# A change to a kernel

A Trainium2 kernel in raw Bass. Each change is traced through the code before it is run; then its result is given, and at the end why.

## The inputs

From the reference program:

~~~python
D_MODEL = 1024
BATCH = 1
SEQ = 256
DEPTH = 1
RET_HEADS = 8
RET_DK = 64
RET_DV = 128
RET_CHUNK = 128
ROPE_BASE = 10000.0
SB_HEADS = 8
SB_DH = 64
SB_BLOCK = 128
PEER_HEADS = 8
N_KEYS = 128
N_EXPERTS = N_KEYS * N_KEYS
PEER_TOPK = 16
PEER_DKEY = 256
PEER_CHUNK = 128
EPS = 1e-6
RET_QK = RET_HEADS * RET_DK
RET_V = RET_HEADS * RET_DV
SB_W = SB_HEADS * SB_DH
IN_SIZES = (RET_QK, RET_QK, RET_V, RET_V, SB_W, SB_W, SB_W, D_MODEL, D_MODEL)
IN_WIDTH = sum(IN_SIZES)
D_MIX = D_MODEL
ATTN_HEADS = 8
ATTN_HD = 64
ATTN_W = ATTN_HEADS * ATTN_HD
MOBA_BLOCK = 256
MOBA_TOPK = 3
Q_BLOCK = 128
REC_HEADS = 4
REC_DK = 128
REC_DV = 128
REC_W = REC_HEADS * REC_DK
REC_VW = REC_HEADS * REC_DV
REC_CHUNK = 64
PEER_NKEYS = 128
PEER_N = PEER_NKEYS * PEER_NKEYS
PEER_TOKEN_BLOCK = 128
NORM_EPS = 1e-6
IN_WIDTHS = [ATTN_W, ATTN_W, ATTN_W, REC_W, REC_W, REC_VW, REC_VW]
IN_COLS = sum(IN_WIDTHS)
IN_SPLITS = [int(c) for c in np.cumsum(IN_WIDTHS)[:-1]]
def setup_inputs(seed=0):
    out = dict(first_inputs(seed))
    for name, value in second_inputs(seed + 1).items():
        if name != "x":
            out[name + "_2"] = value
    return out
def setup_inputs(seed=0):
    import zlib
    import numpy as np
    out = dict(_drawn_inputs(seed))
    spreads = {}
    factors = {'ret_q_norm': 3.087,
     'ret_k_norm': 3.537,
     'ret_group_norm': 3.331,
     'sb_q_norm': 4.626,
     'sb_k_norm': 4.966,
     'rec_norm_g_2': 3.239,
     'norm2_g_2': 5.721}
    for name, (base, spread) in spreads.items():
        noise = np.random.default_rng([zlib.crc32(name.encode()), seed]).standard_normal(out[name].shape)
        drawn = base * np.exp(spread * noise) if base else spread * noise
        out[name] = __import__('jax').numpy.asarray(drawn.astype(out[name].dtype))
    for name, factor in factors.items():
        out[name] = (out[name] * factor).astype(out[name].dtype)
    return out
~~~

## The kernel

This version passes the check below. Parts that the changes do not touch are left out, as marked.

~~~python
from contextlib import ExitStack
import numpy as np
import concourse.bass as bass
from concourse import mybir
P = 128
F32 = mybir.dt.float32
F16 = mybir.dt.float16
F32R = mybir.dt.float32r
U32 = mybir.dt.uint32
ALU = mybir.AluOpType
ACT = mybir.ActivationFunctionType
AX = mybir.AxisListType
D = 1024
S = 256
TT = S // P
KC = D // P
EPS = 1e-6
HEADS = 8
HD = 64
RDV = 128
REC_H = 4
# ... lines 22 to 34 left out
IN1_SLOTS, IN2_SLOTS = slots_of(IN1), slots_of(IN2)
# ... lines 36 to 49 left out
ORDER = [("in1", HALVES * len(IN1_SLOTS)), ("ret", HALVES * 4), ("sb", 4), ("out1", HALVES * 4), ("q1", Q_TILES),
         ("u1", E_TILES), ("v1", E_TILES), ("in2", HALVES * len(IN2_SLOTS)), ("out2", HALVES * 4), ("q2", Q_TILES),
         ("u2", E_TILES), ("v2", E_TILES)]
FIRST, N_SLOTS = {}, 0
for _name, _n in ORDER:
    FIRST[_name] = N_SLOTS
    N_SLOTS += _n
assert all(FIRST[_k] % RING == 0 for _k in ("q1", "u1", "v1", "in2", "q2", "u2", "v2")) and N_SLOTS % RING == 0
# ... lines 58 to 64 left out
def schedule1():
    steps = []
    for s in range(len(IN1_SLOTS)):
        steps.append(("proj", s))
        for i in range(4):
            if s == HEADNORM[i]:
                steps.append(("headnorm", i))
            if s == HEADNORM[i] + (4 if i < 2 else 3):
                steps.append(("headT", i))
        if 8 <= s < 8 + HEADS:
            steps.append(("ret_scores", s - 8))
        if 9 <= s < 9 + HEADS:
            steps.append(("ret_values", s - 9))
        if 15 <= s < 15 + HEADS:
            steps.append(("sb_scores", s - 15))
        if 16 <= s < 16 + HEADS:
            steps.append(("sb_later", s - 16))
        if 17 <= s < 17 + HEADS:
            steps.append(("sb_values", s - 17))
# ... lines 84 to 117 stand in the diff
def block_program(nc, weights, const1, const2, gains, keys_in, x, out):
    with ExitStack() as ctx:
        def sb(name, shape, dt=F32):
            return ctx.enter_context(nc.sbuf_tensor(name, shape, dt))
        def over_at(name, base, at, shape, dt=F32):
            return nc.alloc_sbuf_tensor_at(name, shape, dt, offset=offset_of[base] + at)
        def sem(name):
            return ctx.enter_context(nc.semaphore(name))
# ... lines 126 to 134 left out
        hhi = sb("hhi", [P, KC, S], F32R)
# ... lines 136 to 141 left out
        stat = sb("stat", [P, 8, 16])
        eps = sb("eps", [P, 8])
# ... lines 144 to 151 left out
        scale = work[:, 5120:5376].rearrange("p (t c) -> p t c", t=TT)
# ... lines 153 to 213 left out
        raw2 = {}
# ... lines 215 to 220 left out
        ml, at = carve(at, 2, 384)
        mpT, at = carve(at, 2, 384)
        catT, at = carve(at, KC, S)
        cum, at = carve(at, REC_H, TT, P)
        kk, at = carve(at, REC_H, TT, P)
        dlt, at = carve(at, REC_H, TT, P)
# ... lines 227 to 232 left out
        ry, at = carve(at, TT, REC_H, P)
        rt, at = carve(at, TT, REC_H, P)
# ... lines 235 to 237 left out
        c2a = c2[:, 0:HEADS * 384].rearrange("p (h c) -> p h c", h=HEADS)
# ... lines 239 to 245 left out
        rgain = c2[:, o:o + 512].rearrange("p (h e) -> p h e", h=REC_H)
# ... lines 247 to 252 left out
        def mstat(h, k, t):
            return stat[:, 4, (h % 2) * 6 + 2 * k + t:(h % 2) * 6 + 2 * k + t + 1]
        def mstat2(h, k):
            return stat[:, 4, (h % 2) * 6 + 2 * k:(h % 2) * 6 + 2 * k + 2]
        def level(ap, l):
            h = 1 << (l - 1)
            if len(ap.shape) == 4:
                ap = ap.rearrange("p h t c -> p (h t c)")
            return ap.rearrange("p (n b) -> p n b", b=2 * h), h
# ... lines 262 to 266 left out
        slot_used = sem("slot_used")
        turn_in = sem("turn_in")
        const_in = sem("const_in")
        const2_in = sem("const2_in")
# ... lines 271 to 273 left out
        dve_step = sem("dve_step")
# ... lines 275 to 282 left out
        proj_copied = sem("proj_copied")
# ... lines 284 to 307 left out
        so_ready = sem("sb_out_ready")
        so_copied = sem("sb_out_copied")
        t_ready = sem("transposed")
        t_copied = sem("transposed_copied")
        ya_used = sem("branch_used")
        mix_ready = sem("mixed_ready")
        o_used = sem("out_proj_used")
# ... lines 315 to 320 stand in the diff
        m_out = sem("moba_out_ready")
        m_outc = sem("moba_out_copied")
        g_lbm = sem("rec_lb_max_ready")
        g_lbe = sem("rec_lb_exp_ready")
        g_f = sem("rec_forget_ready")
        g_log = sem("rec_log_ready")
        g_dlt = sem("rec_diff_ready")
        g_exp = sem("rec_exp_ready")
        g_qk = sem("rec_level_ready")
        g_s = sem("rec_scores_ready")
# ... lines 331 to 338 stand in the diff
        for b in (1, 2):
            peer.append({n: sem(f"peer{b}_{n}") for n in (
                "q_copied", "s_ready", "s_copied",
                "gelu_done", "sums_ready", "exp_ready", "sel_ready", "selT_ready", "rows_ready", "eq_ready", "hot_ready",
                "gates_ready", "gates_used", "shi_ready", "pair_ready", "acc_ready", "done")})
        fin_ready = sem("final_ready")
        fgain_in = sem("final_gain_in")
        block = ctx.enter_context(nc.Block())
        def part(k, u):
            w = D // NORM_PARTS[k]
            return slice(u * w, (u + 1) * w)
        def bank(i, a=0, b=512):
            return ps[:, i, a:b]
# ... lines 352 to 354 left out
        head_gain = bank(2, 0, 2 * HD).rearrange("p (i c) -> p i c", i=2)
        head_scale = bank(2, 2 * HD, 2 * HD + 16)
        turned_sin = [bank(i).rearrange("p (h c) -> p h c", c=HD) for i in (3, 6)]
        strict_ps = bank(7, 0, 384)
        Z_BANK = (0, 3)
# ... lines 360 to 397 left out
        def _(pe):
# ... lines 399 to 428 left out
            def natural(lhs, i, u, wait, halves=HALVES, left=None):
                for half in range(halves):
# ... lines 431 to 443 left out
                    mm.then_inc(slot_used, 1)
            def columns(i, u, wait, left=None):
                for half in range(HALVES):
# ... lines 447 to 458 left out
                    mm.then_inc(slot_used, 1)
# ... lines 460 to 462 left out
            def attention1():
                for what, i in schedule1():
# ... lines 465 to 478 left out
                    elif what == "ret_scores":
# ... lines 480 to 483 left out
                        q, kT = headsT1["rq"][rows(i), i // 2, :], headsT1["rk"][rows(i), i // 2, :]
                        pe.matmul(bank(3, 0, S), kT[:, 0:P], q, start=True, stop=True)
                        pe.matmul(bank(3, S, S + P), kT[:, P:S], q[:, P:S], start=True, stop=True).then_inc(rs_ready, 1)
                    elif what == "ret_values":
                        pe.wait_ge(rm_ready, i + 1)
                        if i == 0:
                            pe.wait_ge(proj_copied, 8)
# ... lines 491 to 497 left out
                    elif what == "sb_scores":
# ... lines 499 to 502 left out
                        q, kT = headsT1["sq"][rows(i), i // 2, :], headsT1["sk"][rows(i), i // 2, :]
                        z = Z_BANK[i % 2]
                        pe.matmul(bank(z, 0, S), kT[:, 0:P], q, start=True, stop=True)
                        pe.matmul(bank(z, S, S + P), kT[:, P:S], q[:, P:S], start=True, stop=True).then_inc(z_ready, 1)
# ... lines 507 to 517 left out
                    elif what == "sb_values":
                        pe.wait_ge(w_ready, i + 1)
                        if i == 0:
                            pe.wait_ge(proj_copied, 14)
                        if i >= 2:
                            pe.wait_ge(so_copied, i - 1)
                        w, v = sbt[:, i % 2, 5, :], raw1["sv"][:, :, i * HD:(i + 1) * HD]
# ... lines 525 to 531 left out
                pe.wait_ge(proj_copied, len(IN1_SLOTS))
                for u in range(4):
                    natural(H, FIRST["ret"] + HALVES * u, u, ya_used, left=LEFT["ret"] if u == 0 else None)
                pe.wait_ge(sb_left, 1)
                for u in range(4):
                    natural((sbhi, sblo), FIRST["sb"] + u, 4 + u, ya_used, 1)
                pe.wait_ge(mix_ready, 1)
                turn16(lambda t, c: mixed[:, t, c * P:(c + 1) * P], 1)
                for u in range(4):
# ... lines 541 to 547 stand in the diff
                            columns(FIRST["in2"] + HALVES * i, base + i, proj_copied, LEFT["in2"] if i == 0 else None)
                        else:
                            natural(H, FIRST["in2"] + HALVES * i, base + i, proj_copied)
# ... lines 551 to 563 stand in the diff
                        for c in range(3):
                            mm = pe.transpose(bank(1, c * P, (c + 1) * P), p[:, c * P:(c + 1) * P], ident[:, :])
                        mm.then_inc(m_T, 1)
                    elif what == "m_values":
                        pe.wait_ge(m_Tc, i + 1)
                        if i == 0:
                            pe.wait_ge(proj_copied, base + 10)
                        if i >= 2:
                            pe.wait_ge(m_outc, i - 1)
                        w, v = mpT[:, i % 2, :], raw2["va"][:, :, i * HD:(i + 1) * HD]
                        pe.matmul(ps[rows(i), 2, 0:S], v[:, 0, :], w[:, 0:S], start=True, stop=False,
                                  skip_group_check=True)
# ... lines 576 to 582 stand in the diff
                            for t in range(TT):
                                if i:
                                    pe.wait_ge(g_sc, TT * (i - 1) + t + 1)
                                for h in range(REC_H):
                                    mm = pe.matmul(bank(6 + t, h * P, (h + 1) * P), kl[:, h, t, :], ql[:, h, t, :],
                                                   start=True, stop=True)
                                mm.then_inc(g_s, 1)
                        else:
                            pe.wait_ge(g_sc, TT * 8 - 1)
                            for h in range(REC_H):
                                mm = pe.matmul(bank(6, h * P, (h + 1) * P), kl[:, h, 0, :], ql[:, h, 1, :],
                                               start=True, stop=True)
                            mm.then_inc(g_s, 1)
                    elif what == "rec_values":
                        pe.wait_ge(g_sx, 1)
                        pe.wait_ge(g_sc, TT * 8)
                        pe.wait_ge(proj_copied, base + 12)
                        ir = raw2["ir"]
                        for t in range(TT):
                            for h in range(REC_H):
                                mm = pe.matmul(bank(6 + t, h * P, (h + 1) * P), Ssum[:, t, h, :], ir[:, t, h * P:(h + 1) * P],
                                               start=True, stop=(t == 0))
                                if t:
# ... lines 606 to 612 stand in the diff
                            mm = pe.transpose(bank(6 + b, j * S + t * P, j * S + (t + 1) * P), ry[:, t, 2 * b + j, :],
                                              ident[:, :])
                    mm.then_inc(t_ready, 1)
                for u in range(4):
                    natural(H, FIRST["out2"] + HALVES * u, 4 + u, o_used, left=LEFT["cat"] if u == 0 else None)
            def experts(b, keys):
                n = peer[b]
                first_q, first_u, first_v = FIRST[f"q{b + 1}"], FIRST[f"u{b + 1}"], FIRST[f"v{b + 1}"]
                def tile(j, dst, left=None):
                    for kc in range(KC):
                        if left is not None and kc % 2 == 0:
                            pe.wait_ge(left_ready, left + kc // 2 + 1)
                        c = slice(kc * P, (kc + 1) * P)
                        mm = split_product(dst, (whi[:, j, c], wlo[:, j, c]), (hhi[:, kc, :], hlo[:, kc, :]),
                                           kc == 0, kc == KC - 1)
                    mm.then_inc(slot_used, 1)
                for h in range(HEADS + 1):
# ... lines 630 to 636 left out
                    if h:
# ... lines 638 to 641 left out
                        for t in range(TT):
                            for c in range(2):
                                kT = keys[:, c if b == 0 else 2 * g + c, :]
                                mm = pe.matmul(bank(6 + g % 2, (2 * t + c) * P, (2 * t + c + 1) * P),
                                               qT[:, g % 2, c, t * P:(t + 1) * P], kT, start=True, stop=True)
                        mm.then_inc(n["s_ready"], 1)
                def gates(k, base, c):
                    pe.wait_ge(n["hot_ready"], k * 2 + (base + c + 1))
                    if not (isinstance(k, int) and k * 2 + base + c < 2):
                        pe.wait_ge(n["gates_used"], k * 2 + (base + c - 1))
# ... lines 652 to 680 left out
                def v_round(k, first=False, last=False, gate_after=()):
                    for j in range(RING):
# ... lines 683 to 695 left out
                        mm.then_inc(slot_used, 1)
# ... lines 697 to 716 left out
        def _(eng):
            steps = [0]
            def settle(ins):
                steps[0] += 1
                ins.then_inc(act_step, 1)
                eng.wait_ge(act_step, steps[0])
            def square(k, t, u):
                c, at = part(k, u), t * NORM_PARTS[k] + u
                eng.activation(xs[:, t, c], xres[:, t, c], ACT.Square, accum_out=stat[:, 0, at:at + 1]).then_inc(nsq, 1)
            def roots(k, g):
                a, b = NORM_GROUPS[k][g]
                eng.wait_ge(nvar, NORM_AT[k] + g + 1)
                eng.activation(stat[:, 2, a:b], stat[:, 1, a:b], ACT.Sqrt).then_inc(nstd, 1)
            def norm(k, end):
                for g, (a, b) in enumerate(NORM_GROUPS[k]):
                    roots(k, g)
                    eng.wait_ge(nrec, NORM_AT[k] + g + 1)
                    for t in range(a, b):
                        eng.activation(scale[:, t, :], ident[:, :], ACT.Copy, scale=stat[:, 3, t:t + 1]).then_inc(nscale, 1)
# ... lines 736 to 743 left out
            def highs_to(end):
                for m in range(split[0], end):
                    eng.wait_ge(slot_in[m % RING], 16 * (m // RING + 1))
                    if m >= RING:
                        eng.wait_ge(slot_used, m - RING + 1)
                    eng.activation(whi[:, m % RING, :], ring[:, m % RING, :], ACT.Copy).then_inc(hi_ready[m % RING], 1)
# ... lines 750 to 766 left out
            def through(name, func, ready, done):
                eng.wait_ge(proj_copied, ready)
                eng.activation(raw1[name], raw1[name], func).then_inc(done, 1)
            def attention1():
                for what, i in schedule1():
                    if what == "proj":
# ... lines 773 to 775 left out
                        eng.wait_ge(slot_used, HALVES * (i + 1))
                        if name in squares1:
                            eng.activation(squares1[name][:, :, off:off + SC], out, ACT.Square).then_inc(hsq, 1)
                        eng.activation(raw1[name][:, :, off:off + SC], out, ACT.Copy).then_inc(proj_copied, 1)
# ... lines 780 to 783 left out
                    elif what == "headnorm":
                        eng.wait_ge(hsum, i + 1)
                        eng.activation(stat[:, 7, :], stat[:, 5, :], ACT.Sqrt, bias=eps[:, 0:1], scale=1.0 / HD).then_inc(hstd, 1)
                    elif what == "headT":
                        name = ("rq", "rk", "sq", "sk")[i]
                        for r in range(2):
                            eng.wait_ge(hTr, 2 * i + r + 1)
                            eng.activation(headsT1[name][:, 2 * r:2 * r + 2, :],
                                           bank((7, 1)[r]).rearrange("p (j c) -> p j c", j=2), ACT.Copy).then_inc(hTc, 1)
                    elif what == "ret_values":
                        eng.wait_ge(rv_ready, i + 1)
                        eng.activation(rety[:, :, i, :], bank(6, 0, S).rearrange("p (t c) -> p t c", t=TT), ACT.Copy)\
# ... lines 796 to 798 left out
                    elif what == "ret_norm" and i == 2:
                        eng.wait_ge(rg_var, 1)
                        eng.activation(stat[:, 4, :], stat[:, 5, :], ACT.Sqrt).then_inc(rg_std, 1)
                    elif what == "sb_scores":
# ... lines 803 to 806 left out
                        settle(eng.activation(b[:, 2, :], bank(Z_BANK[i % 2], 0, 384), ACT.Abs))
                        settle(eng.activation(b[:, 3, :], b[:, 2, :], ACT.Exp, scale=-1.0))
                        eng.activation(b[:, 4, :], b[:, 3, :], ACT.Ln, bias=1.0).then_inc(ln_ready, 1)
# ... lines 810 to 812 left out
                        eng.activation(b[:, 3, :], b[:, 2, :], ACT.Exp).then_inc(wexp_ready, 1)
                    elif what == "sb_values":
                        eng.wait_ge(so_ready, i + 1)
                        eng.activation(sbT[rows(i), i // 2, :], ps[rows(i), 2, 0:S], ACT.Copy).then_inc(so_copied, 1)
                turned(0)
                through("ga", ACT.Sigmoid, 22, ga_opened)
                through("gb", ACT.Sigmoid, 26, gb_opened)
# ... lines 820 to 825 stand in the diff
                eng.activation(lbs[:, 4:6, :], lbs[:, 2:4, :], ACT.Exp).then_inc(g_lbe, 1)
                for what, i in schedule2():
                    if what == "proj":
                        name, off = IN2_SLOTS[i]
                        u = base + i
                        eng.wait_ge(slot_used, FIRST["in2"] + HALVES * (i + 1))
                        dst = (colT[name][:, off // P:off // P + 2, :] if name in colT else raw2[name][:, :, off:off + SC])
                        eng.activation(dst, bank(4 + u % 2).rearrange("p (t c) -> p t c", t=2), FUNC.get(name, ACT.Copy))\
                           .then_inc(proj_copied, 1)
                        highs_to(FIRST["in2"] + HALVES * (i + 1) + RING)
                    elif what == "m_scores":
                        eng.wait_ge(m_max, i + 1)
                        for t in range(TT):
# ... lines 839 to 844 stand in the diff
                            eng.wait_ge(m_out, i - 1)
                        eng.activation(mpT[:, i % 2, :], bank(1, 0, 384), ACT.Copy).then_inc(m_Tc, 1)
                    elif what == "m_values":
                        eng.wait_ge(m_out, i + 1)
                        eng.activation(catT[rows(i), i // 2, :], ps[rows(i), 2, 0:S], ACT.Copy).then_inc(m_outc, 1)
                    elif what == "rec_prep":
                        eng.wait_ge(g_f, 1)
                        eng.activation(dlt.rearrange("p h t c -> p (h t c)"), colT["fr"].rearrange("p h c -> p (h c)"),
                                       ACT.Ln).then_inc(g_log, 1)
                    elif what == "rec_decay" and i:
                        eng.wait_ge(g_dlt, i)
                        if i < 8:
                            v, h = level(dlt, i)
                            eng.activation(v[:, :, h:], v[:, :, h:], ACT.Exp)
                            eng.activation(v[:, :, 0:h], v[:, :, 0:h], ACT.Exp, scale=-1.0).then_inc(g_exp, 1)
                        else:
                            eng.activation(dlt[:, :, 0, :], dlt[:, :, 0, :], ACT.Exp, scale=-1.0)
                            eng.activation(dlt[:, :, 1, :], cum[:, :, 1, :], ACT.Exp).then_inc(g_exp, 1)
                    elif what == "rec_level" and i == 8:
                        eng.wait_ge(g_s, TT * 8 + 1)
                        eng.activation(Sx.rearrange("p h c -> p (h c)"), bank(6), ACT.Copy).then_inc(g_sx, 1)
# ... lines 866 to 876 stand in the diff
                                   ACT.Copy).then_inc(t_copied, 1)
                highs_to(FIRST["out2"] + RING)
                residual_squares(1)
            def experts(b):
                n = peer[b]
                first_q, first_u, first_v = FIRST[f"q{b + 1}"], FIRST[f"u{b + 1}"], FIRST[f"v{b + 1}"]
                def high(m, j, k=0):
                    eng.wait_ge(slot_in[j], k * 16 + 16 * (m // RING + 1))
                    eng.wait_ge(slot_used, k * RING + (m - RING + 1))
                    eng.activation(whi[:, j, :], ring[:, j, :], ACT.Copy).then_inc(hi_ready[j], 1)
                for h in range(HEADS + 1):
                    if h < HEADS:
                        eng.wait_ge(slot_used, first_q + 2 * h + 2)
                        if h >= 2:
                            eng.wait_ge(n["s_ready"], h - 1)
                        eng.activation(qT[:, h % 2, :, :], bank(4 + h % 2).rearrange("p (c t) -> p c t", c=2), ACT.Copy)\
# ... lines 893 to 895 left out
                    if h:
                        eng.wait_ge(n["s_ready"], h)
                        eng.activation(scores_of(h - 1),
                                       bank(6 + (h - 1) % 2).rearrange("p (t c k) -> p t c k", t=TT, c=2), ACT.Copy)\
# ... lines 900 to 908 left out
                def left(p, j):
                    eng.activation(shi[:, j, :, :], act[:, bass.ds(p * 2, 2), :], ACT.Copy).then_inc(n["shi_ready"], 1)
# ... lines 911 to 928 left out
                eng.wait_ge(slot_used, first_u + E_TILES)
# ... lines 930 to 961 left out
            eng.dma_start(c2, const2).then_inc(const2_in, 16)
# ... lines 963 to 980 left out
        def _(eng):
            steps = [0]
            def tick(ins):
                steps[0] += 1
                ins.then_inc(dve_step, 1)
            def settle(ins):
                tick(ins)
                eng.wait_ge(dve_step, steps[0])
            def square(k, u):
                c, at = part(k, u), NORM_PARTS[k] + u
                tick(eng.scalar_tensor_tensor(xs[:, 1, c], xres[:, 1, c], 1.0, xres[:, 1, c], ALU.mult, ALU.mult,
                                              accum_out=stat[:, 0, at:at + 1]))
            def reciprocals(k, g):
                (a, b), n = NORM_GROUPS[k][g], NORM_PARTS[k]
                eng.wait_ge(nsq, SQUARES_AT[k] + (ACT_SQUARES[k] if b == TT else ACT_SQUARES[k] // 2))
                eng.wait_ge(dve_step, steps[0])
                sums = stat[:, 0, a * n:b * n]
                if n > 1:
                    settle(eng.tensor_reduce(stat[:, 1, a:b], sums.rearrange("p (t u) -> p t u", u=n), AX.X, ALU.add))
                    sums = stat[:, 1, a:b]
                eng.tensor_scalar(stat[:, 1, a:b], sums, 1.0 / D, EPS, ALU.mult, ALU.add).then_inc(nvar, 1)
                eng.wait_ge(nstd, NORM_AT[k] + g + 1)
                eng.reciprocal(stat[:, 3, a:b], stat[:, 2, a:b]).then_inc(nrec, 1)
            def norm(k):
                for g in range(len(NORM_GROUPS[k])):
                    reciprocals(k, g)
                for c in range(KC):
                    eng.wait_ge(n_hi, KC * k + c // 2 * 2 + 2)
                    last = eng.scalar_tensor_tensor(hlo[:, c, :], bank(c // 2, (c % 2) * S, (c % 2 + 1) * S),
                                                    gcol[:, k, c:c + 1], hhi[:, c, :].bitcast(F32), ALU.mult, ALU.subtract)
                    if c % 2:
                        last.then_inc(left_ready, 1)
            def rest(b, src):
                c = slice(2 * b, 2 * b + 2)
# ... lines 1015 to 1024 stand in the diff
                eng.wait_ge(left_ready, LEFT["in1"] + 4)
                for k in range(2):
                    tick(eng.tensor_tensor(rope_gain[:, k], rope[:, :, 2 * k:2 * k + 2, :],
                                           hgain[:, k:k + 1, :].unsqueeze(2).to_broadcast([P, TT, 2, HD]), ALU.mult))
                tick(eng.tensor_scalar(head_gain[:, 0], hgain[:, 2, :], HD ** -0.5, None, ALU.mult))
                tick(eng.tensor_copy(head_gain[:, 1], hgain[:, 3, :]))
                for what, i in schedule1():
                    if what == "proj" and i in DVE_SPLITS:
                        m = HALVES * i + 1 + RING
                        eng.wait_ge(slot_in[m % RING], 16 * (m // RING + 1))
                        eng.wait_ge(slot_used, m - RING + 1)
                        eng.tensor_copy(whi[:, m % RING, :], ring[:, m % RING, :]).then_inc(hi_ready[m % RING], 1)
                    elif what == "headnorm":
                        name = ("rq", "rk", "sq", "sk")[i]
                        X = tiles(raw1[name])
# ... lines 1040 to 1042 left out
                        eng.tensor_reduce(stat[:, 5, :], tiles(squares1[name]), AX.X, ALU.add).then_inc(hsum, 1)
                        eng.wait_ge(hstd, i + 1)
                        settle(eng.reciprocal(head_scale, stat[:, 7, :]))
                        eng.wait_ge(proj_copied, HEADNORM[i] + 1)
                        settle(eng.tensor_tensor(X, X, over(head_scale, HD), ALU.mult))
                        if i < 2:
                            X4, A4 = (v.rearrange("p (t h) c -> p t h c", t=TT) for v in (X, tiles(tmpA)))
                            cs, sn = (rope_gain[:, i, :, k:k + 1, :].to_broadcast([P, TT, HEADS, HD]) for k in range(2))
                            for t in range(TT):
                                tick(eng.tensor_tensor(turned_sin[t], X4[:, t], sn[:, t], ALU.mult))
                            settle(eng.tensor_tensor(A4, X4, cs, ALU.mult))
                            H2 = HD // 2
                            for t in range(TT):
                                x, a, s = X4[:, t], A4[:, t], turned_sin[t]
                                tick(eng.tensor_tensor(x[:, :, 0:H2], a[:, :, 0:H2], s[:, :, H2:HD], ALU.subtract))
                                last = eng.tensor_tensor(x[:, :, H2:HD], a[:, :, H2:HD], s[:, :, 0:H2], ALU.add)
# ... lines 1059 to 1068 left out
                    elif what == "ret_norm":
                        Y = rety.rearrange("p t h c -> p (t h) c")
                        A = xs.rearrange("p t (h c) -> p (t h) c", c=RDV)
# ... lines 1072 to 1076 left out
                        elif i == 1:
                            eng.wait_ge(dve_step, steps[0])
# ... lines 1079 to 1088 left out
                        else:
                            eng.wait_ge(dve_step, steps[0])
# ... lines 1091 to 1093 left out
                    elif what == "sb_scores":
# ... lines 1095 to 1100 left out
                        eng.wait_ge(dve_step, steps[0])
# ... lines 1102 to 1104 left out
                    elif what == "sb_later":
                        b = sbt[:, i % 2, :, :]
                        eng.wait_ge(later_ready, i + 1)
                        eng.wait_ge(dve_step, steps[0])
# ... lines 1109 to 1119 left out
                eng.wait_ge(proj_copied, len(IN1_SLOTS))
                for u in range(8):
# ... lines 1122 to 1124 left out
                    if u < 4:
                        eng.wait_ge(slot_used, FIRST["ret"] + HALVES * (u + 1))
                        eng.tensor_tensor(mixed[:, :, c], y, raw1["ga"][:, :, c], ALU.mult).then_inc(ya_used, 1)
                    else:
                        eng.wait_ge(slot_used, FIRST["sb"] + u - 4 + 1)
                        eng.tensor_tensor(tmpA[:, :, 0:SC], y, raw1["gb"][:, :, c], ALU.mult).then_inc(ya_used, 1)
                        eng.wait_ge(ya_used, u + 1)
                        last = eng.tensor_tensor(mixed[:, :, c], mixed[:, :, c], tmpA[:, :, 0:SC], ALU.add)
                        if u < 7:
                            settle(last)
                last.then_inc(mix_ready, 1)
                for b in range(4):
                    eng.wait_ge(t_copied, 4 + b + 1)
                    rest(b, turned(b))
                residual(0)
            def residual(k):
                for u in range(4):
                    c = slice(u * SC, (u + 1) * SC)
                    eng.wait_ge(slot_used, FIRST[f"out{k + 1}"] + HALVES * (u + 1))
                    eng.tensor_tensor(xres[:, :, c], xres[:, :, c], bank(4 + u % 2).rearrange("p (t c) -> p t c", t=TT),
                                      ALU.add).then_inc(o_used, 1)
                    eng.wait_ge(o_used, 4 * k + u + 1)
                    square(2 * k + 1, u)
            def attention2():
                base = len(IN1_SLOTS)
                eng.wait_ge(const2_in, 16)
                settle(eng.tensor_tensor(lbs[:, 0, :], lbl[:, 0, :], lbl[:, 1, :], ALU.max))
                tick(eng.tensor_tensor(lbs[:, 2, :], lbl[:, 0, :], lbs[:, 0, :], ALU.subtract))
                eng.tensor_tensor(lbs[:, 3, :], lbl[:, 1, :], lbs[:, 0, :], ALU.subtract).then_inc(g_lbm, 1)
                tick(eng.memset(qL, 0.0))
                tick(eng.memset(kL, 0.0))
                tick(eng.memset(Ssum, 0.0))
                eng.wait_ge(g_lbe, 1)
                settle(eng.tensor_tensor(lbs[:, 0, :], lbs[:, 4, :], lbs[:, 5, :], ALU.add))
                settle(eng.reciprocal(lbs[:, 1, :], lbs[:, 0, :]))
                settle(eng.tensor_tensor(lbs[:, 6, :], lbs[:, 4, :], lbs[:, 1, :], ALU.mult))
                settle(eng.tensor_scalar(lbs[:, 7, :], lbs[:, 6, :], -1.0, 1.0, ALU.mult, ALU.add))
                for what, i in schedule2():
                    if what == "m_scores":
                        l = ml[:, i % 2, :]
# ... lines 1165 to 1179 stand in the diff
                        for h in range(REC_H):
                            tick(eng.tensor_scalar(f[:, h, :], f[:, h, :], lbs[:, 7, h:h + 1], lbs[:, 6, h:h + 1],
                                                   ALU.mult, ALU.add))
                        eng.wait_ge(dve_step, steps[0])
                        eng.tensor_scalar(kk.rearrange("p h t c -> p (h t c)"), f.rearrange("p h c -> p (h c)"), -1.0, 1.0,
                                          ALU.mult, ALU.add).then_inc(g_f, 1)
                        eng.wait_ge(g_log, 1)
                        for h in range(REC_H):
                            for t in range(TT):
# ... lines 1189 to 1195 stand in the diff
                            eng.tensor_tensor(d, c, c[:, :, h - 1:h].to_broadcast([P, c.shape[1], 2 * h]), ALU.subtract)\
                               .then_inc(g_dlt, 1)
                        else:
                            eng.tensor_tensor(dlt[:, :, 0, :], cum[:, :, 0, :],
                                              cum[:, :, 0, P - 1:P].to_broadcast([P, REC_H, P]), ALU.subtract)\
                               .then_inc(g_dlt, 1)
                    elif what == "rec_take":
                        for t in range(TT):
                            eng.wait_ge(g_s, TT * i + t + 1)
                            m = lmask[:, i:i + 1, :].bitcast(U32).to_broadcast([P, REC_H, P])
                            eng.copy_predicated(Ssum[:, t, :, :], m, bank(6 + t).rearrange("p (h c) -> p h c", h=REC_H))\
                               .then_inc(g_sc, 1)
# ... lines 1208 to 1248 stand in the diff
                residual(1)
            def top16(ins, tmp, vals, ids):
                for s, v in zip(ins, vals):
                    tick(eng.max(v[:, 0:8], s))
                eng.wait_ge(dve_step, steps[0])
                for s, w, v, x in zip(ins, tmp, vals, ids):
                    tick(eng.max_index(x[:, 0:8], v[:, 0:8], s))
                    tick(eng.match_replace(w, v[:, 0:8], s, -3.0e38))
                eng.wait_ge(dve_step, steps[0])
                for w, v in zip(tmp, vals):
                    tick(eng.max(v[:, 8:16], w))
                eng.wait_ge(dve_step, steps[0])
                for w, v, x in zip(tmp, vals, ids):
                    tick(eng.max_index(x[:, 8:16], v[:, 8:16], w))
                eng.wait_ge(dve_step, steps[0])
            def experts(b):
                n = peer[b]
                first_v = FIRST[f"v{b + 1}"]
                for h in range(HEADS):
                    eng.wait_ge(n["s_copied"], h + 1)
                    for t in range(TT):
# ... lines 1270 to 1272 left out
                        last = eng.tensor_tensor(s.rearrange("p (a b) -> p a b", a=TOPK), over(val[:, 0, :], TOPK),
                                                 val[:, 1:2, :].to_broadcast([P, TOPK, TOPK]), ALU.add)
                        settle(last)
# ... lines 1276 to 1280 left out
                for t in range(TT):
                    tick(eng.tensor_scalar(posab[:, 0, :, :], pos[:, t, :, :], 4, None, ALU.logical_shift_right))
                    tick(eng.tensor_scalar(posab[:, 1, :, :], pos[:, t, :, :], TOPK - 1, None, ALU.bitwise_and))
                    tick(eng.tensor_copy(idxf[:, :, :, :], idx[:, t, :, :, :]))
                    eng.wait_ge(dve_step, steps[0])
# ... lines 1286 to 1301 left out
                eng.wait_ge(dve_step, steps[0])
# ... lines 1303 to 1313 left out
                def hot(k, c, base, half, j):
                    at = k * (2 * TOK) + c * TOK
                    eng.tensor_tensor(eq1[:, j], iota[:, half * HALF:(half + 1) * HALF].unsqueeze(1).to_broadcast([P, TOK, HALF]),
                                      over(row(0, at), HALF), ALU.is_equal).then_inc(n["eq_ready"], 1)
                    eng.tensor_tensor(hot2[:, j], iota[:, :].unsqueeze(1).to_broadcast([P, TOK, NKEY]), over(row(1, at), NKEY),
                                      ALU.is_equal)
                    eng.wait_ge(n["eq_ready"], k * 2 + (base + c + 1))
                    eng.tensor_tensor(hot1[:, j, 0], eq1[:, j], over(row(2, at), HALF), ALU.mult)
                    eng.tensor_tensor(hot1[:, j, 1], eq1[:, j], over(row(3, at), HALF), ALU.mult).then_inc(n["hot_ready"], 1)
                def apply(k, c, base, half, j):
                    eng.wait_ge(n["gates_ready"], k * 2 + (base + c + 1))
# ... lines 1325 to 1366 left out
                for a in range(4):
                    if a < 3:
                        eng.wait_ge(n["acc_ready"], a + 1)
                    else:
                        eng.wait_ge(slot_used, first_v + E_TILES)
# ... lines 1372 to 1470 left out
~~~

## The check

Each version is built for the chip and then run in the instruction-level simulator with its race detector on. The run must end, and the outputs must be finite and agree with the reference within bounds. A version can fail by a data race, a semaphore race, a deadlock, NaN or inf, wrong values, a read of memory that it has not written, or a refusal by the build. The simulator fills memory that was never written with NaN and refuses most reads of bytes that still belong to an earlier tile.

## Change 1, to the kernel above

~~~diff
--- before.py
+++ after.py
@@ -84,34 +84,37 @@
         if s in (18, 20, 22, 24):
             steps.append(("ret_norm", (s - 18) // 2))
     return steps
+SCORES_AT = (8, 9, 10, 11, 12, 12, 13, 13)
 def schedule2():
     steps = []
-    for s in range(8 + HEADS + 2):
-        level, head = s - 4, s - 8
+    for s in range(SCORES_AT[-1] + 3):
+        level = s - 4
+        def heads(late):
+            return [h for h in range(HEADS) if SCORES_AT[h] + late == s]
         if 0 <= level < 9:
             steps.append(("rec_decay", level))
         if 1 <= level < 9:
             steps.append(("rec_take", level - 1))
-        if 0 <= level < 9:
+        if 1 <= level < 9:
             steps.append(("rec_factors", level))
-        if 1 <= head <= HEADS:
-            steps.append(("m_norm", head - 1))
+        for h in heads(1):
+            steps.append(("m_norm", h))
         if s < len(IN2_SLOTS):
             steps.append(("proj", s))
         if s == 3:
             steps.append(("rec_prep", 0))
         if 0 <= level < 9:
             steps.append(("rec_level", level))
-        if 0 <= head < HEADS:
-            steps.append(("m_scores", head))
-        if 1 <= head <= HEADS:
-            steps.append(("m_turn", head - 1))
-        if 2 <= head:
-            steps.append(("m_values", head - 2))
+        for h in heads(0):
+            steps.append(("m_scores", h))
+        for h in heads(1):
+            steps.append(("m_turn", h))
+        for h in heads(2):
+            steps.append(("m_values", h))
         if level == 9:
             steps.append(("rec_values", 0))
         if level == 10:
-            steps.append(("rec_squares", 0))
+            steps.append(("rec_gate", 0))
         if level == 11:
             steps.append(("rec_norm", 0))
     return steps
@@ -315,6 +318,7 @@
         m_ready = sem("moba_scores_ready")
         m_max = sem("moba_max_ready")
         m_exp = sem("moba_exp_ready")
+        m_rec = sem("moba_reciprocal_ready")
         m_prob = sem("moba_probs_ready")
         m_T = sem("moba_transposed")
         m_Tc = sem("moba_transposed_copied")
@@ -331,8 +335,9 @@
         g_sc = sem("rec_scores_used")
         g_sx = sem("rec_cross_copied")
         g_y = sem("rec_values_ready")
-        g_yc = sem("rec_values_copied")
-        g_var = sem("rec_var_ready")
+        g_sq = sem("rec_squares_ready")
+        g_sum = sem("rec_sums_ready")
+        c_hi = sem("heads_highs_ready")
         g_std = sem("rec_std_ready")
         g_out = sem("rec_gated_ready")
         peer = []
@@ -541,7 +546,6 @@
                     natural(H, FIRST["out1"] + HALVES * u, u, o_used, left=LEFT["mix"] if u == 0 else None)
             def attention2():
                 base = len(IN1_SLOTS)
-                pe.wait_ge(const2_in, 16)
                 for what, i in schedule2():
                     if what == "proj":
                         if IN2_SLOTS[i][0] in colT:
@@ -551,13 +555,14 @@
                     elif what == "m_scores":
                         if i == 0:
                             pe.wait_ge(proj_copied, base + 8)
-                        else:
-                            pe.wait_ge(m_max, i)
+                        elif i >= 2:
+                            pe.wait_ge(m_max, i - 1)
                         q, kT = colT["qa"][rows(i), i // 2, :], colT["ka"][rows(i), i // 2, :]
-                        pe.matmul(bank(0, 0, P), q[:, 0:P], kT[:, 0:P], start=True, stop=True)
-                        pe.matmul(bank(0, P, P + S), q[:, P:S], kT, start=True, stop=True).then_inc(m_ready, 1)
+                        z = Z_BANK[i % 2]
+                        pe.matmul(bank(z, 0, P), q[:, 0:P], kT[:, 0:P], start=True, stop=True)
+                        pe.matmul(bank(z, P, P + S), q[:, P:S], kT, start=True, stop=True).then_inc(m_ready, 1)
                     elif what == "m_turn":
-                        pe.wait_ge(m_prob, i + 1)
+                        pe.wait_ge(m_prob, TT * (i + 1))
                         if i:
                             pe.wait_ge(m_Tc, i)
                         p = ml[:, i % 2, :]
@@ -576,7 +581,10 @@
                         pe.matmul(ps[rows(i), 2, P:S], v[:, 1, :], w[:, S:S + P], start=False, stop=True,
                                   skip_group_check=True).then_inc(m_out, 1)
                     elif what == "rec_level":
-                        pe.wait_ge(g_qk, i + 1)
+                        if i:
+                            pe.wait_ge(g_qk, i)
+                        else:
+                            pe.wait_ge(g_f, 1)
                         kl, ql = ((kk, colT["qr"].rearrange("p h (t c) -> p h t c", t=TT)) if i == 0 else (kL2, qL2) if i % 2
                                   else (kL, qL))
                         if i < 8:
@@ -606,7 +614,7 @@
                                     mm = pe.matmul(bank(6 + t, h * P, (h + 1) * P), Sx[:, h, :], ir[:, 0, h * P:(h + 1) * P],
                                                    start=False, stop=True)
                             mm.then_inc(g_y, 1)
-                pe.wait_ge(g_out, 1)
+                pe.wait_ge(g_out, TT * REC_H)
                 for b in range(2):
                     for j in range(2):
                         for t in range(TT):
@@ -820,6 +828,10 @@
                 highs_to(FIRST["out1"] + RING)
                 turned(1)
                 residual_squares(0)
+            def heads_high(b):
+                eng.wait_ge(slot_used, FIRST["out2"])
+                eng.wait_ge(m_outc, 4 * b + 4)
+                eng.activation(hhi[:, 2 * b:2 * b + 2, :], catT[:, 2 * b:2 * b + 2, :], ACT.Copy).then_inc(c_hi, 1)
             def attention2():
                 base = len(IN1_SLOTS)
                 eng.wait_ge(g_lbm, 1)
@@ -839,6 +851,11 @@
                             c = slice(0, P) if t == 0 else slice(P, P + S)
                             eng.activation(ml[:, i % 2, c], ml[:, i % 2, c], ACT.Exp, bias=mstat(i, 0, t),
                                            accum_out=mstat(i, 1, t)).then_inc(m_exp, 1)
+                    elif what == "m_norm":
+                        eng.wait_ge(m_rec, i + 1)
+                        for t in range(TT):
+                            c = slice(0, P) if t == 0 else slice(P, P + S)
+                            eng.activation(ml[:, i % 2, c], ml[:, i % 2, c], ACT.Copy, scale=mstat(i, 2, t)).then_inc(m_prob, 1)
                     elif what == "m_turn":
                         eng.wait_ge(m_T, i + 1)
                         if i >= 2:
@@ -866,11 +883,15 @@
                     elif what == "rec_values":
                         for t in range(TT):
                             eng.wait_ge(g_y, t + 1)
-                            eng.activation(ry[:, t, :, :].rearrange("p h c -> p (h c)"), bank(6 + t), ACT.Copy)\
-                               .then_inc(g_yc, 1)
+                            eng.activation(rt[:, t, :, :].rearrange("p h c -> p (h c)"), bank(6 + t), ACT.Square)\
+                               .then_inc(g_sq, 1)
+                    elif what == "rec_gate":
+                        heads_high(0)
                     elif what == "rec_norm":
-                        eng.wait_ge(g_var, 1)
-                        eng.activation(stat[:, 7, 0:8], stat[:, 6, 0:8], ACT.Sqrt).then_inc(g_std, 1)
+                        eng.wait_ge(g_sum, 1)
+                        eng.activation(stat[:, 7, 0:8], stat[:, 5, 0:8], ACT.Sqrt, bias=eps[:, 0:1], scale=1.0 / P)\
+                           .then_inc(g_std, 1)
+                heads_high(1)
                 for b in range(2):
                     eng.wait_ge(t_ready, 8 + b + 1)
                     eng.activation(hhi[:, 4 + 2 * b:6 + 2 * b, :], bank(6 + b).rearrange("p (j c) -> p j c", j=2),
@@ -1015,10 +1036,6 @@
                 eng.tensor_tensor(hlo[:, c, :], src, hhi[:, c, :].bitcast(F32), ALU.subtract).then_inc(left_ready, 1)
             def turned(i):
                 return bank(i).rearrange("p (j c) -> p j c", j=2)
-            def split_left(b, src):
-                c = slice(2 * b, 2 * b + 2)
-                settle(eng.tensor_copy(hhi[:, c, :], src[:, c, :]))
-                rest(b, src[:, c, :])
             def over(ap, n):
                 return ap.unsqueeze(2).to_broadcast([P, ap.shape[1], n])
             def attention1():
@@ -1165,15 +1182,12 @@
                         eng.wait_ge(m_ready, i + 1)
                         if i >= 2:
                             eng.wait_ge(m_T, i - 1)
-                        settle(eng.scalar_tensor_tensor(l, bank(0, 0, 384), HD ** -0.5, c2a[:, i, :], ALU.mult, ALU.add))
+                        settle(eng.scalar_tensor_tensor(l, bank(Z_BANK[i % 2], 0, 384), HD ** -0.5, c2a[:, i, :], ALU.mult, ALU.add))
                         eng.tensor_reduce(mstat(i, 0, 0), l[:, 0:P], AX.X, ALU.max, negate=True)
                         eng.tensor_reduce(mstat(i, 0, 1), l[:, P:P + S], AX.X, ALU.max, negate=True).then_inc(m_max, 1)
                     elif what == "m_norm":
-                        l = ml[:, i % 2, :]
                         eng.wait_ge(m_exp, TT * (i + 1))
-                        settle(eng.reciprocal(mstat2(i, 2), mstat2(i, 1)))
-                        eng.tensor_scalar(l[:, 0:P], l[:, 0:P], mstat(i, 2, 0), None, ALU.mult)
-                        eng.tensor_scalar(l[:, P:P + S], l[:, P:P + S], mstat(i, 2, 1), None, ALU.mult).then_inc(m_prob, 1)
+                        eng.reciprocal(mstat2(i, 2), mstat2(i, 1)).then_inc(m_rec, 1)
                     elif what == "rec_prep":
                         f = colT["fr"]
                         eng.wait_ge(proj_copied, base + 4)
@@ -1189,7 +1203,8 @@
                                 tick(eng.tensor_tensor_scan(cum[:, h, t, :], ones2, dlt[:, h, t, :], 0.0, ALU.mult, ALU.add))
                         eng.wait_ge(dve_step, steps[0])
                     elif what == "rec_decay" and i:
-                        eng.wait_ge(g_qk, i)
+                        if i >= 2:
+                            eng.wait_ge(g_qk, i - 1)
                         if i < 8:
                             d, h = level(dlt, i)
                             c = level(cum, i)[0]
@@ -1208,41 +1223,37 @@
                     elif what == "rec_factors":
                         q = colT["qr"].rearrange("p h (t c) -> p h t c", t=TT)
                         ql, kl = (qL2, kL2) if i % 2 else (qL, kL)
-                        if i == 0:
-                            eng.wait_ge(g_f, 1)
-                            eng.nop().then_inc(g_qk, 1)
+                        eng.wait_ge(g_exp, i)
+                        if i >= 2:
+                            eng.wait_ge(g_s, TT * (i - 1))
+                        if i < 8:
+                            d, h = level(dlt, i)
+                            eng.tensor_tensor(level(ql, i)[0][:, :, h:], d[:, :, h:], level(q, i)[0][:, :, h:], ALU.mult)
+                            eng.tensor_tensor(level(kl, i)[0][:, :, 0:h], d[:, :, 0:h], level(kk, i)[0][:, :, 0:h], ALU.mult)\
+                               .then_inc(g_qk, 1)
                         else:
-                            eng.wait_ge(g_exp, i)
-                            if i >= 2:
-                                eng.wait_ge(g_s, TT * (i - 1))
-                            if i < 8:
-                                d, h = level(dlt, i)
-                                eng.tensor_tensor(level(ql, i)[0][:, :, h:], d[:, :, h:], level(q, i)[0][:, :, h:], ALU.mult)
-                                eng.tensor_tensor(level(kl, i)[0][:, :, 0:h], d[:, :, 0:h], level(kk, i)[0][:, :, 0:h], ALU.mult)\
-                                   .then_inc(g_qk, 1)
-                            else:
-                                eng.tensor_tensor(ql[:, :, 1, :], dlt[:, :, 1, :], q[:, :, 1, :], ALU.mult)
-                                eng.tensor_tensor(kl[:, :, 0, :], dlt[:, :, 0, :], kk[:, :, 0, :], ALU.mult).then_inc(g_qk, 1)
-                    elif what == "rec_squares":
-                        Y = ry.rearrange("p t h c -> p (t h) c")
-                        A = rt.rearrange("p t h c -> p (t h) c")
-                        eng.wait_ge(g_yc, TT)
-                        settle(eng.tensor_tensor(A, Y, Y, ALU.mult))
-                        settle(eng.tensor_reduce(stat[:, 5, 0:8], A, AX.X, ALU.add))
-                        eng.tensor_scalar(stat[:, 6, 0:8], stat[:, 5, 0:8], 1.0 / P, EPS, ALU.mult, ALU.add).then_inc(g_var, 1)
+                            eng.tensor_tensor(ql[:, :, 1, :], dlt[:, :, 1, :], q[:, :, 1, :], ALU.mult)
+                            eng.tensor_tensor(kl[:, :, 0, :], dlt[:, :, 0, :], kk[:, :, 0, :], ALU.mult).then_inc(g_qk, 1)
+                    elif what == "rec_values":
+                        eng.wait_ge(g_sq, TT)
+                        eng.tensor_reduce(stat[:, 5, 0:8], rt.rearrange("p t h c -> p (t h) c"), AX.X, ALU.add).then_inc(g_sum, 1)
+                    elif what == "rec_gate":
+                        eng.wait_ge(proj_copied, base + len(IN2_SLOTS))
+                        gr = raw2["gr"].rearrange("p t (h c) -> p t h c", c=P)
+                        for t in range(TT):
+                            tick(eng.tensor_tensor(gr[:, t], gr[:, t], rgain, ALU.mult))
+                        eng.wait_ge(c_hi, 1)
+                        rest(0, catT[:, 0:2, :])
                     elif what == "rec_norm":
                         eng.wait_ge(g_std, 1)
-                        settle(eng.reciprocal(stat[:, 5, 0:8], stat[:, 7, 0:8]))
-                        settle(eng.tensor_tensor(Y, Y, over(stat[:, 5, 0:8], P), ALU.mult))
+                        settle(eng.reciprocal(stat[:, 6, 0:8], stat[:, 7, 0:8]))
                         for t in range(TT):
-                            tick(eng.tensor_tensor(ry[:, t], ry[:, t], rgain, ALU.mult))
-                        eng.wait_ge(dve_step, steps[0])
-                        eng.wait_ge(proj_copied, base + len(IN2_SLOTS))
-                        eng.tensor_tensor(Y, Y, raw2["gr"].rearrange("p t (h c) -> p (t h) c", c=P), ALU.mult)\
-                           .then_inc(g_out, 1)
-                eng.wait_ge(m_outc, HEADS)
-                for b in range(2):
-                    split_left(b, catT)
+                            for h in range(REC_H):
+                                eng.scalar_tensor_tensor(ry[:, t, h, :], bank(6 + t, h * P, (h + 1) * P),
+                                                         stat[:, 6, t * REC_H + h:t * REC_H + h + 1], gr[:, t, h, :],
+                                                         ALU.mult, ALU.mult).then_inc(g_out, 1)
+                eng.wait_ge(c_hi, 2)
+                rest(1, catT[:, 2:4, :])
                 for b in range(2, 4):
                     eng.wait_ge(t_copied, 8 + b - 1)
                     rest(b, turned(4 + b))
~~~

### Trace

**1. The diff, hunk by hunk.**
- `schedule2`: heads are placed by `SCORES_AT`, with two heads in s=12 and two in s=13. `rec_factors 0` is dropped and `rec_squares` becomes `rec_gate`.
- Semaphores: `m_rec`, `g_sq`, `g_sum`, `c_hi` are added; `g_yc`, `g_var` are gone.
- PE: the `const2_in` wait is removed; `m_scores` alternates banks 0 and 3; `m_turn` waits for `TT * (i + 1)` on `m_prob`; `rec_level` waits for `g_f` or `g_qk`; the final `g_out` wait is 8.
- ACT: `heads_high` writes `hhi` chunks 0 to 3. A new `m_norm` scales `ml`. `rec_values` squares banks 6 and 7 into `rt`. The square root takes a bias and scale.
- DVE: `split_left` goes; `m_scores` reads `Z_BANK`; `m_norm` is only a reciprocal. `rec_decay` and `rec_factors` are renumbered. `rec_gate` multiplies `gr` by `rgain`; `rec_norm` reads PSUM and writes `ry`.

**2. Schedule by hand.** The range is `SCORES_AT[-1] + 3` = 16, so s = 0..15 and level reaches 11. `rec_norm` (s=15) is therefore emitted. The tail of the schedule for the MoBA parts, in emission order:
- s=11: norm 2, scores 3, turn 2, values 1.
- s=12: norm 3, scores 4, scores 5, turn 3, values 2.
- s=13: norm 4, norm 5, scores 6, scores 7, turn 4, turn 5, values 3, rec_values.
- s=14: norm 6, norm 7, turn 6, turn 7, values 4, values 5, rec_gate.
- s=15: values 6, values 7, rec_norm.

Each head appears once per kind, in ascending order, so counts of the form i+1 remain the right shape. Three engines walk this same list, each taking its own branch.

**3. Early recurrence steps.** For `rec_level 0`, PE waits on `g_f` ≥ 1, which the write of `kk` increments. The removed `nop` waited for the same value. DVE in `rec_prep` passes `proj_copied` at base+4 before it. The lines that fix which slots hold `qr` are left out, but the removed path offered no later `qr` wait than this one. For `rec_factors 1`, `g_qk` becomes 1 and PE at level 1 asks 1; level 8 asks 8, and 8 increments exist. `rec_decay 2` waits for `g_qk` ≥ 1, hence factors 1 have read `dlt`. `rec_decay 1` has no such reader before it, and the scans are settled by `eng.wait_ge(dve_step, steps[0])`. The renumbering agrees.

**4. The removed `const2_in` wait on PE.** Do the printed PE branches of `attention2` read `c2`? Among what they read are `colT`, `kk`, `kL`, `ml`, `mpT`, `Ssum`, `Sx`, `ir`, `ry`, `ident`; none of them reads `c2`. DVE keeps `eng.wait_ge(const2_in, 16)` for its own reads. Nothing printed needs the wait on PE.

**5. Score banks.** PE at head i ≥ 2 waits for `m_max` ≥ i-1, the last reduce of head i-2, which comes after the settled read of `bank(Z_BANK[i % 2], 0, 384)`. For head 2 that is `m_max` ≥ 1, head 0 on bank 0. For head 7 it is `m_max` ≥ 6, head 5 on bank 3. The width is 384 fp32, 1536 bytes, inside one 2 KiB bank. Reuse is ordered.

**6. The new ACT `m_norm`.** The chain is exp, `m_exp`, the DVE wait `TT * (i + 1)`, reciprocal, `m_rec`, then the ACT copies. The in-place reread of `ml` on ACT is thus ordered through DVE, and `m_prob` rises by 2 per head, matching PE's wait. The scale is a [P,1] SBUF operand, which the activation accepts.

**7. Step 12, the first pair.** DVE scores 5 has `eng.wait_ge(m_T, i - 1)`, so `m_T` ≥ 4, the transpose of head 3. PE emits turn 3 after scores 4 and 5. Can PE get there? Scores 4 needs `m_max` ≥ 3 and scores 5 needs ≥ 4; heads 0 to 3 gave 4 by s=11. Turn 3 needs `m_prob` ≥ 8 from ACT norm 3, which leads s=12, and `m_Tc` ≥ 3 from ACT turn 2 in s=11. So `m_T` becomes 4 while ACT stands in scores 5 on `m_max` ≥ 6. DVE proceeds, ACT is released, and turn 3 copies. This step gets through because only one head turns here.

**8. Step 13, the second pair.** At entry, with s=12 completed: `m_max` = 6, `m_T` = 4, `m_Tc` = 4, `m_prob` = 8. Norms 4 and 5 raise `m_prob` to 12.
- PE: scores 6 (`m_max` ≥ 5) and scores 7 (≥ 6) pass. Turn 4 needs `m_prob` ≥ 10 and `m_Tc` ≥ 4, both met, so `m_T` = 5.
- DVE: scores 6 asks `m_T` ≥ 5, met, so `m_max` = 7.
- ACT: scores 6 asks `m_max` ≥ 7, met, and its exps run.
- DVE: scores 7 asks `m_ready` ≥ 8, met, and `m_T` ≥ 7-1 = 6. That value is head 5's transpose.
- PE: turn 5 has `if i: pe.wait_ge(m_Tc, i)`, so `m_Tc` ≥ 5. That value is ACT's copy of head 4, `ACT.Copy).then_inc(m_Tc, 1)` in ACT turn 4.
- ACT: turn 4 stands after scores 7 in the list, because `for h in heads(0)` precedes `for h in heads(1)`. ACT scores 7 does `eng.wait_ge(m_max, i + 1)`, so `m_max` ≥ 8, which only DVE scores 7 gives.

Question: is there another route to any of the three? `m_max` rises once per DVE head, `m_T` once per PE turn, `m_Tc` once per ACT turn, all in printed lines. ACT executes its waits in program order and cannot pass to turn 4. The cycle is DVE scores 7 → PE turn 5 → ACT turn 4 → ACT scores 7 → DVE scores 7. None of it depends on timing.

**9. Does the old spacing explain why this is new?** With one head per step, DVE's `m_T` ≥ i-1 asked for a turn one step earlier, already past on every engine. The pair in s=13 makes heads 6 and 7 require turns 4 and 5, both emitted later in the same step, and the single bank 1 for transposes forces the ACT copy between them.

**10. Later hunks, briefly.** `rec_values` squares banks 6 and 7 into `rt`; `rec_norm` multiplies one PSUM operand with an SBUF one, and `g_out` reaches 8. The lines placing `rt`, `ry`, and `catT` are printed as separate carvings. These DVE and ACT parts lie after the stop and are not reached.

**11. Weighing.** No race was established in the steps before s=13. The cycle in step 8 is certain on every schedule. The forecast is that DVE, PE and ACT stop with `m_max` = 7, `m_T` = 5, `m_Tc` = 4, and the run ends as a deadlock.

Verdict before the run: it deadlocks (chance of passing: 3 in 100).

### Result

The version deadlocked.

~~~text
DeadlockException: Deadlock detected!
simulate(): machine quiescent with 31 timeline(s) still parked — deadlock:
  core 0 I-10408: parked on SemWait { wait: SyncWait { sync_type: semaphore, id: 108, ant_name: Some("lo_ready0"), wait_mode: sem_ge_reg, wait_value: None, wait_reg: Some("SP_SP___fori_66_i_snap_69") }, receive_overhead_ns: 0 }
  core 0 I-145: parked on SemWait { wait: SyncWait { sync_type: semaphore, id: 104, ant_name: Some("hi_ready0"), wait_mode: sem_ge_reg, wait_value: None, wait_reg: Some("Pool_tmp_142") }, receive_overhead_ns: 35 }
  core 0 I-4817: parked on SemWait { wait: SyncWait { sync_type: semaphore, id: 168, ant_name: Some("moba_transposed_copied"), wait_mode: sem_ge_imm, wait_value: Some(5), wait_reg: None }, receive_overhead_ns: 29 }
[cut]
~~~

## Trying a fix

Step 8 found it: I-4817, parked on moba_transposed_copied at 5, is PE turn 5; the cut message hides DVE and ACT. At s=14, PE turn 7 would likewise hold back values 4, which ACT turn 6 needs. The schedule must put values before turns before scores.

~~~diff
--- before.py
+++ after.py
@@ -106,10 +106,10 @@
         if 0 <= level < 9:
             steps.append(("rec_level", level))
+        for h in heads(2):
+            steps.append(("m_values", h))
+        for h in heads(1):
+            steps.append(("m_turn", h))
         for h in heads(0):
             steps.append(("m_scores", h))
-        for h in heads(1):
-            steps.append(("m_turn", h))
-        for h in heads(2):
-            steps.append(("m_values", h))
         if level == 9:
             steps.append(("rec_values", 0))
~~~

At s=13 ACT copies turn 4 before scores 6 and 7, so PE turn 5 and then DVE scores 7 proceed. At s=14 values 4 and 5 precede turn 6, giving ACT its `m_out` counts. Buffer guards and counts are unchanged. The remaining risk is the first complete run of `rec_gate`, `heads_high` and `rec_norm`, whose buffers partly rest on left-out lines; their printed waits look sufficient. Chance of passing: 85 in 100.

The patched version passed the check.

The run confirms that the reordered schedule ends with correct outputs; it was not run on a chip. The patch cures the fault but over-orders. "The schedule must put values before turns before scores" is false: turn 4 before scores 7 and values 4 before turn 7 already break both cycles. PE scores now stand behind the `m_prob` waits of the turns in their step, also in the steps with one head, where no cycle called for it. The s=14 block was counted, not separately run.

## Why change 1 failed

The deciding rule comes from the code: each engine follows `schedule2()` in order, so the chain that starts at a wait, through the waits listed earlier on the engines that must release it, must not come back to that wait. At s=14 the same rule applies through `m_out`, raised by PE values. In the first kernel, one head per step put turn i-2 a whole step before scores i. The Trainium skill, under Debugging Trainium Hangs, names an unsatisfiable set of semaphore waits as a usual cause of a hang. A chip would be expected to hang too, but none was run.

The trace in hindsight. Step 8 decided it: its counts recompute, with `m_max` 7, `m_T` 5 and `m_Tc` 4 at the stop, and `m_prob` reaching 12 after norms 4 and 5. Step 7 correctly found that s=12 gets through, because only head 3 turns there. The trace stopped at s=13 and did not count the second block at s=14. Step 3 left the slots of `qr` open, as unprinted, and the failing run did not reach the `rec_values` and `rec_norm` parts of step 10; the patched version keeps those parts and passes. In step 9, "already past on every engine" holds for the order of the list only: ACT may still be short of its copy of that turn when DVE waits for it.

To carry over. When a shared schedule places two items of a software pipeline in one step, walk every engine's list and follow each wait from engine to engine, through whatever stands earlier in each list: the chain must not come back to that wait. A wait for a stage listed later in the same step is not enough for a deadlock: at s=12 of the failing version DVE scores 5 waits for turn 3, listed after it, and gets through.
